# A change to a kernel

A Trainium2 kernel in raw Bass. Each change is traced through the code before it is run; then its result is given, and at the end why.

## The inputs

From the reference program:

~~~python
D_MODEL = 1024
BATCH = 1
SEQ = 256
DEPTH = 1
MLA_HEADS = 8
MLA_Q_RANK = 384
MLA_KV_RANK = 256
MLA_NOPE_DIM = 128
MLA_ROPE_DIM = 64
MLA_V_DIM = D_MODEL // MLA_HEADS
ROPE_THETA = 10000.0
Q_BLOCK = 128
DIL_GROUPS = ((128, 1), (512, 4), (2048, 16))
DIL_HEADS = 8
DIL_HEAD_DIM = D_MODEL // DIL_HEADS
N_DIL_HEADS = len(DIL_GROUPS) * DIL_HEADS
REL_BUCKETS = 32
REL_MAX_DIST = 1024
N_EXPERTS = 16
EC_CAPACITY_FACTOR = 2
D_FF_EXPERT = 2 * D_MODEL
N_BRANCHES = 2
NORM_EPS = 1e-6
NEG_INF = -1e30
COLS_DIL = len(DIL_GROUPS) * 3 * DIL_HEADS * DIL_HEAD_DIM
SPLIT_SIZES = (MLA_Q_RANK, MLA_KV_RANK, MLA_ROPE_DIM, COLS_DIL, N_BRANCHES * D_MODEL)
D_IN = sum(SPLIT_SIZES)
DEPTH_2 = 2
N_MIXERS = 2
N_SSD_LAYERS = (DEPTH_2 + N_MIXERS - 1) // N_MIXERS
N_LRU_LAYERS = DEPTH_2 // N_MIXERS
SSD_EXPAND = 2
SSD_D_INNER = SSD_EXPAND * D_MODEL
SSD_HEADDIM = 64
SSD_HEADS = SSD_D_INNER // SSD_HEADDIM
SSD_GROUPS = 4
SSD_HPG = SSD_HEADS // SSD_GROUPS
SSD_D_STATE = 128
def setup_inputs(seed=0):
    out = dict(first_inputs(seed))
    for name, value in second_inputs(seed + 1).items():
        if name != "x":
            out[name + "_2"] = value
    return out
def setup_inputs(seed=0):
    import zlib
    import numpy as np
    out = dict(_drawn_inputs(seed))
    spreads = {}
    factors = {'g_norm_mix': 6.433,
     'g_q_lat': 8.0,
     'g_kv_lat': 8.0,
     'g_norm_ffn': 3.61,
     'ssd_conv_b_2': 3.615,
     'lru_b_in_2': 2.698,
     'lru_conv_b_2': 2.911,
     'lru_b_gx_2': 26.328,
     'lru_b_ga_2': 46.653,
     'lru_b_out_2': 3.82,
     'ffn_conv_b_2': 4.27}
    for name, (base, spread) in spreads.items():
        noise = np.random.default_rng([zlib.crc32(name.encode()), seed]).standard_normal(out[name].shape)
        drawn = base * np.exp(spread * noise) if base else spread * noise
        out[name] = __import__('jax').numpy.asarray(drawn.astype(out[name].dtype))
    for name, factor in factors.items():
        out[name] = (out[name] * factor).astype(out[name].dtype)
    return out
~~~

## The kernel

This version passes the check below. Parts that the changes do not touch are left out, as marked.

~~~python
import itertools
from contextlib import ExitStack
import concourse.bass as bass
from concourse import mybir
F32 = mybir.dt.float32
BF16 = mybir.dt.bfloat16
I32 = mybir.dt.int32
ALU = mybir.AluOpType
ACT = mybir.ActivationFunctionType
AX = mybir.AxisListType
P = 128
T = 256
TC = T // P
D = 1024
KD = D // P
# ... lines 16 to 18 left out
HEADS, NOPE, ROPE = 8, 128, 64
# ... lines 20 to 24 left out
MLA_SCALE = (NOPE + ROPE) ** -0.5
# ... lines 26 to 67 left out
COL, PIECES, N_TILES = column_map()
EARLY = len(ROW_TILES[0])
CONST = {"ident": (0, 128), "tri": (128, 128), "ones": (256, 128), "after": (384, 128),
         "rot": (512, 128), "iota": (640, 256), "freq": (896, 1), "eps": (897, 1), "token": (898, 1),
# ... lines 72 to 167 left out
def norm_bank(name):
    if name in ("ssd2", "ssd3"):
        return 4
    if name == "mix_post0":
        return 7
    return {"mix1": 7, "lat_kv": 7, "mix_pre0": 2}.get(name, 3)
def norm_list():
# ... lines 175 to 180 left out
    for i, (name, chunks, width) in enumerate(order):
        out[name] = (i, chunks, width, done)
# ... lines 183 to 185 left out
NORM = norm_list()
PRE = ("mix_pre0", "ffn_pre0", "mix_pre1", "ffn_pre1")
POST = ("mix_post0", "ffn_post0", "mix_post1", "ffn_post1")
ADDED = {n: i + 1 for i, n in enumerate(("ffn1", "final", "mix_pre0", "mix_post0", "ffn_pre0", "ffn_post0", "mix_pre1",
                                         "mix_post1", "ffn_pre1", "ffn_post1"))}
SEMS = ["x_loaded", "pos_loaded", "bias_in", "const_loaded", "early_loaded", "small_loaded", "router_in",
        "rows_t", "cols_ready", "x_t", "x_ready", "cond_ready", "ada_row", "ada_col", "mod_ready",
        "dve_chain", "rope_ready", "pos_done", "bias_hot", "bias_dve", "bias_fold", "near_ready", "far_t", "far_bt", "far_ps", "far_hot", "far_out", "far_ready", "sq_ready", "sq_added", "ss_ps",
        "std_ready", "rstd_ready", "h_ready", "h1_act", "h1_dve", "pj_ps", "pj_ev", "rot_ps", "rope_tmp", "rope_out",
        "s_ps", "s_read", "nmx_ready", "p_exp", "rden_ready", "p_norm", "pt_ps", "pt_ev",
        "o_ps", "o_ev", "o_read", "g_ready", "oa_gated", "mix_tmp", "mix_ready", "x1_ps", "x_new", "h2_part",
# ... lines 197 to 203 stand in the diff
        "m_ev", "up_ps", "up_ev", "conv_tmp", "conv_g", "conv_done", "gelu_done", "am_ready", "ly_ps",
        "ly_ready", "lcv_done", "lg_gate_ps", "lsig", "lam_act", "lam_ready",
        "la_act", "lb_chain", "lb_sqrt", "lh_ready", "out_ps", "out_ev", "out_stored", "pads_zero"]
def program(nc, A, out):
    with ExitStack() as ctx:
        def sb(name, n, dt=F32):
            return ctx.enter_context(nc.sbuf_tensor(name, [P, n], dt))
        s = {n: ctx.enter_context(nc.semaphore(n)) for n in SEMS}
        slot_in = [ctx.enter_context(nc.semaphore(f"slot_in{i}")) for i in range(RING_MOE)]
# ... lines 213 to 216 left out
        xT_ = sb("xT", KD * T)
        hT_ = sb("hT", KD * T)
        so_ = sb("so", 2 * KD * T)
        stdt = sb("std", T)
        rstd = sb("rstd", T)
        tiny = sb("tiny", 720)
        PS = ctx.enter_context(nc.psum_tensor("PS", [P, 8, 512], F32))
# ... lines 224 to 226 left out
        ident, ones, tri, after, rot = (cst(n) for n in ("ident", "ones", "tri", "after", "rot"))
        tri_ones = const[:, 128:384]
        iota, freq, eps, token, same_expert, bucket_row = (
            cst(n) for n in ("iota", "freq", "eps", "token", "same_expert", "bucket_row"))
        sq_, oa_ = so_[:, 0:KD * T], so_[:, KD * T:2 * KD * T]
        xT, hT, sq, oaT = (t.rearrange("p (k t) -> p k t", t=T) for t in (xT_[:, :], hT_[:, :], sq_, oa_))
        mixT = sq
        def slot(i, k, n, base=0):
            return arena[:, i * SLOT + base:i * SLOT + base + k * n].rearrange("p (k n) -> p k n", n=n)
# ... lines 236 to 250 left out
        bias = [view(arena, S4 + 1024 * h, 2, 512) for h in range(HEADS)]
# ... lines 252 to 285 left out
        lgT = stdt
# ... lines 287 to 293 left out
        comb = stdt
# ... lines 295 to 347 left out
        def _(sp):
# ... lines 349 to 352 left out
            def at(name, j, k, n, base=0):
                return slot(ST.slots[name][j], k, n, base)
# ... lines 355 to 359 left out
            def load_dil(j):
                for half in range(2):
                    q, i = (2 * j + half) // 9, (2 * j + half) % 9
# ... lines 363 to 429 left out
            sp.wait_ge(s["ss_ps"], NORM["ffn1"][0] + 1)
# ... lines 431 to 486 left out
            for i in range(4):
                half, c = i // 2, i % 2
                sp.wait_ge(s["out_ev"], i + 1)
                sp.dma_start(out[0, c * P:(c + 1) * P, 512 * half:512 * half + 512],
                             xout[:, c, 512 * half:512 * half + 512]).then_inc(s["out_stored"], 16)
            sp.wait_ge(s["out_stored"], 64)
        @block.gpsimd
        def _(pool):
# ... lines 495 to 497 left out
            for layer in range(2):
                pool.wait_ge(s["x_new"], 24 + 16 * layer)
                for i in range(4):
                    pool.memset(fpad[i][:, :, 0:2], 0.0).then_inc(s["pads_zero"], 1)
                if layer == 0:
                    pool.wait_ge(s["x_new"], 32)
                    pool.memset(pads[:, :, 0:3], 0.0).then_inc(s["pads_zero"], 1)
        @block.scalar
        def _(act):
# ... lines 507 to 525 left out
            def squares(name, src, ready, dst=sq, bias_col=None):
                for p in range((NORM[name][1] + 1) // 2):
                    if ready:
                        sem, v = ready(p)
                        act.wait_ge(s[sem], v)
                    n = min(2, NORM[name][1] - 2 * p)
                    if bias_col is None:
                        ins = act.activation(dst[:, 2 * p:2 * p + n, :], src(p, n), ACT.Square)
                    else:
                        for u in range(n):
                            c = bias_col + 2 * p + u
# ... lines 537 to 548 stand in the diff
                    act.wait_ge(s[sem], v)
                act.wait_ge(s["ss_ps"], NORM[name][0])
                squares(name, src, ready, sq, bias_col)
                root(name)
            def x_piece(p, n):
                return xT[:, 2 * p:2 * p + n, :]
            def x_at(end):
                return lambda p: ("x_new", end - KD + 2 * p + 2)
            squares("mix1", x_piece, lambda p: ("x_ready", p + 1))
            root("mix1")
# ... lines 559 to 566 left out
            act.wait_ge(s["h_ready"], 1)
            for k in range(0, KD, 2):
                act.activation(by_class_out(hT[:, k, :]), by_class(sq[:, k, :]), ACT.Identity,
                               bias=mod[:, k:k + 1], scale=A1[:, k:k + 1]).then_inc(s["h1_act"], 1)
# ... lines 571 to 589 left out
            root("lat_q")
            evac(7, gaT[:, 1, :])
            root("lat_kv")
# ... lines 593 to 607 left out
            def exps(a):
# ... lines 609 to 612 left out
                for c in range(TC):
                    src = PS[:, 2 * (a % 2), T * c:T * c + T] if a < 8 else prob[a % 2][:, c, :]
                    act.activation(prob[a % 2][:, c, 0:w], src, ACT.Exp,
                                   bias=nmx[:, a % 2, c:c + 1], scale=MLA_SCALE if a < 8 else 1.0,
# ... lines 617 to 664 left out
            root("ffn1")
            act.activation(tiny[:, 119:120], eps, ACT.Exp)
            act.wait_ge(s["mod_ready"], 5)
            def h2_affine(k):
                act.wait_ge(s["h2_part"], k // 2 + 1)
                act.activation(hT[:, k, :], hT[:, k, :], ACT.Identity, bias=mod[:, 24 + k:25 + k],
                               scale=A2[:, k:k + 1]).then_inc(s["h_ready"], 1)
# ... lines 672 to 679 left out
            for c in range(TC):
                act.activation(lg[:, c, :], PS[:, 1, N_EXP * c:N_EXP * c + N_EXP], ACT.Exp, bias=rmx[:, c:c + 1],
# ... lines 682 to 700 left out
            act.wait_ge(s["ss_ps"], NORM["final"][0])
# ... lines 702 to 705 left out
            for p in range(4):
                for k in (2 * p, 2 * p + 1):
                    c = COL["g_final"] + k
                    ins = act.activation(oaT[:, k, :], xT[:, k, :], ACT.Square, scale=cols[:, c:c + 1])
                ins.then_inc(s["sq_ready"], 1)
            root("final")
            act.wait_ge(s["var_ready"], 2)
            act.wait_ge(s["rstd_ready"], NORM["mix_pre0"][0])
            act.activation(stdt[:, :], var, ACT.Sqrt, bias=eps, scale=1.0 / D).then_inc(s["std_ready"], 1)
# ... lines 715 to 723 left out
            for t in range(4, NX):
                act.wait_ge(*tile_done(s, used, "z_ps", ["ssd_x"], t - 3))
                act.wait_ge(s["cv_done"], t - 3)
                act.activation(pads[:, t % 4, 3:3 + T], PS[:, t % 3, 0:T], ACT.Copy).then_inc(s["xc_ev"], 1)
# ... lines 728 to 730 left out
            def z_copy(t):
                act.wait_ge(*tile_done(s, used, "z_ps", ["ssd_x", "ssd_z"], NX - 3 + t))
                act.activation(zs[:, t, :], PS[:, t % 3, 0:T], ACT.Copy).then_inc(s["z_ready"], 1)
            def group_squares(g):
                act.wait_ge(s["ss_ps"], NORM[f"ssd{g}"][0])
# ... lines 736 to 738 left out
            for i in range(NZ):
# ... lines 740 to 745 left out
                if i % 4 == 2:
                    g = i // 4
                    act.wait_ge(s["z_ready"], 4 * g + 4)
                    act.activation(zs[:, 4 * g:4 * g + 4, :], zs[:, 4 * g:4 * g + 4, :], ACT.Silu
                                   ).then_inc(s["zs_ready"], 1)
                if i % 4 == 0 and i >= 8:
                    root(f"ssd{i // 4 - 2}")
            root("ssd2")
            group_squares(3)
            root("ssd3")
            def post_act(name, bias_col=None):
                b0, r = 0 if name == "mix_post0" else 4, POST.index(name)
                act.wait_ge(s["ss_ps"], NORM[name][0])
# ... lines 759 to 765 stand in the diff
                act.wait_ge(s["pads_zero"], pz)
                def up_copy(i, u, first):
                    fb, nt = u // 4, u % 4
                    n = 8 * i + u + up0
                    if nt < 3:
                        act.wait_ge(s["up_ps"], 6 * i + 3 * fb + nt + 1 + 24 * layer)
                    else:
                        act.wait_ge(used, q0 + 6 * i + 3 * fb + 2)
                    act.wait_ge(s["conv_done"], n + 1)
# ... lines 775 to 790 left out
            act.activation(lam_b, lam_b, ACT.Exp, scale=-1.0).then_inc(s["lam_act"], 1)
# ... lines 792 to 795 left out
            for t in range(NL):
                c = COL["lru_b_in_2"] + NL + t
                if t < 4:
                    act.wait_ge(s["raw_ev"], 4 * PRE.index("mix_pre1") + t + 1)
# ... lines 800 to 804 left out
                act.activation(pads[:, t % 4, 3:3 + T], src, ACT.Identity, bias=cols[:, c:c + 1]
                               ).then_inc(s["ly_ready"], 1)
            def y_tile(t):
                m, c = NL + t, COL["lru_b_in_2"] + t
                act.wait_ge(*tile_done(s, used, "ly_ps", ["lru_in"], m - 3))
                act.activation(yb[:, t, :], PS[:, m % 4, 0:T], ACT.Identity if t < N_Y_GELU else ACT.Gelu_apprx_tanh,
                               bias=cols[:, c:c + 1]).then_inc(s["ly_ready"], 1)
            def gate_act(h):
                act.wait_ge(s["lg_gate_ps"], h + 1)
                for half, (dst, b) in enumerate(((gx, "lru_b_gx_2"), (ga, "lru_b_ga_2"))):
                    act.activation(dst[:, h, :], PS[:, 4 + h % 4, T * half:T * half + T], ACT.Sigmoid,
                                   bias=cols[:, COL[b] + h:COL[b] + h + 1]).then_inc(s["lsig"], 1)
# ... lines 817 to 823 left out
            for h in range(NL):
                act.activation(la[:, h, :], ga[:, h, :], ACT.Exp, scale=lam_c[:, h:h + 1]).then_inc(s["la_act"], 1)
                act.activation(lt[:, h, :], ga[:, h, :], ACT.Tanh, scale=lam_d[:, h:h + 1]).then_inc(s["la_act"], 1)
                if h in (4, 8, 9):
                    y_tile((4, 8, 9).index(h) + 4)
            for h in range(NL):
                act.wait_ge(s["lb_chain"], 2 * h + 2)
                act.activation(lt[:, h, :], lt[:, h, :], ACT.Sqrt).then_inc(s["lb_sqrt"], 1)
# ... lines 832 to 838 left out
            for b in range(4):
                act.wait_ge(s["xr_ps"], b + 1)
                act.activation(xres[:, b // 2, 512 * (b % 2):512 * (b % 2) + 512], PS[:, b, :],
                               ACT.Copy).then_inc(s["xr_ev"], 1)
            post_act("ffn_post1")
            act.wait_ge(s["ss_ps"], NORM["ffn_post1"][0] + 1)
            act.wait_ge(s["rstd_ready"], NORM["ffn_post1"][0])
            act.activation(stdt[:, 0:2].rearrange("p (c o) -> p c o", o=1), PS[:, 4:6, 0:1], ACT.Sqrt, bias=eps,
                           scale=1.0 / D).then_inc(s["std_ready"], 1)
        @block.tensor
        def _(pe):
            def arrived(name, j):
                pe.wait_ge(slot_in[ST.slots[name][j]], ST.need[name][j])
            def tile(dst, pairs, last_sem=None, inc=1, norm=None):
                dsts = dst if isinstance(dst, list) else [dst]
                n = len(pairs) // len(dsts)
                for i, (l, r) in enumerate(pairs):
                    if norm:
                        pe.wait_ge(s["h_ready"], NORM[norm][3] + i + 1)
# ... lines 858 to 861 left out
            def square_sum(name, src):
                _, chunks, _, _ = NORM[name]
                for k in range(chunks):
                    if k % 2 == 0:
                        pe.wait_ge(s["sq_ready"], PIECE0[name] + k // 2 + 1)
                    mm = pe.matmul(PS[:, norm_bank(name), 0:T], ones, src[:, k, :], start=(k == 0),
                                   stop=(k == chunks - 1))
                mm.then_inc(s["ss_ps"], 1)
            def norm_pe(name):
                pe.wait_ge(s["std_ready"], NORM[name][0])
# ... lines 872 to 891 left out
            def ada_rows(j):
# ... lines 893 to 897 left out
                for kk in range(2):
                    k = 2 * jj + kk
                    for q in range(4):
                        mm = pe.matmul(PS[32 * q:32 * q + 32, 7 if g else 6, :],
                                       condT[:, k:k + 1].broadcast_to([P, 32]), w[:, kk, 512 * q:512 * q + 512],
                                       start=(k == 0), stop=(k == KD - 1), skip_group_check=True)
# ... lines 904 to 910 left out
            for j in range(4):
                ada_rows(j)
                if j == 0:
                    pe.wait_ge(s["std_ready"], 1)
# ... lines 915 to 983 left out
            pe.wait_ge(s["h_ready"], 1 + 3)
# ... lines 985 to 998 left out
            pe.wait_ge(s["h_ready"], 1 + 5)
# ... lines 1000 to 1010 left out
            for t in range(34, 38):
                gate_tile(t)
                if t == 34:
                    pe.wait_ge(s["small_loaded"], 16 * (len(PIECES) - EARLY + 4))
                    rows_turn(2, range(1, 4))
                    pe.wait_ge(s["std_ready"], 2)
# ... lines 1017 to 1045 left out
            pe.wait_ge(s["std_ready"], 3)
# ... lines 1047 to 1126 left out
            def last_rows(name, chunks, w, moving, incs, sums=True):
                b0 = 0 if name == "mix_post0" else 4
                for b in range(4):
# ... lines 1130 to 1133 left out
                    mm.then_inc(s["row_ps"], 1)
                if sums:
                    pe.wait_ge(s["std_ready"], NORM[name][0])
                    pe.wait_ge(s["sq_added"], ADDED[name])
                    dst = PS[:, norm_bank(name), 0:T]
                    pe.matmul(dst, ones, sq[:, 0, :], start=True, stop=False, skip_group_check=True).then_inc(used, incs)
                    pe.wait_ge(s["sq_ready"], PIECE0[name] + 4)
                    pe.matmul(dst, ones, sq[:, 6, :], start=False, stop=False, skip_group_check=True)
                    pe.matmul(dst, ones, sq[:, 7, :], start=False, stop=True, skip_group_check=True
                              ).then_inc(s["ss_ps"], 1)
            def out_mm(k, n):
                w = slot(ST.slots["out"][k // 4], 4, D)
                return pe.matmul(PS[:, 4 + n // 2, T * (n % 2):T * (n % 2) + T], w[:, k % 4, P * n:P * n + P],
                                 mixT[:, k, :], start=opens(k == 0, n), stop=(k == 7), skip_group_check=True)
# ... lines 1148 to 1150 left out
            for k in range(6):
# ... lines 1152 to 1160 left out
                if k == 1:
                    pe.wait_ge(s["router_in"], 16)
                    pe.wait_ge(s["wr_ready"], 1)
                    for kk in range(KD):
                        g = kk % 4
                        mm = pe.matmul(PS[32 * g:32 * g + 32, 1, 32:33], wr[:, kk, :], mod[:, 24 + kk:25 + kk],
                                       start=(kk < 4), stop=(kk >= 4), skip_group_check=True)
                    mm.then_inc(s["lgt_ps"], 1)
            def router_part(p):
                for k in (2 * p, 2 * p + 1):
                    pe.wait_ge(s["x_new"], k + 1)
                    g = k % 4
                    mm = pe.matmul(PS[32 * g:32 * g + 32, 0, 0:T], wr2[:, k, :], xT[:, k, :], start=(k < 4),
                                   stop=(k >= 4), skip_group_check=True)
# ... lines 1175 to 1185 left out
            sums = PS[:, norm_bank("ffn1"), 0:T]
            pe.wait_ge(s["sq_added"], ADDED["ffn1"])
            pe.matmul(sums, ones, oaT[:, 0, :], start=True, stop=False, skip_group_check=True)
            router_part(3).then_inc(s["lgt_ps"], 1)
            pe.wait_ge(s["sq_ready"], PIECE0["ffn1"] + 4)
            for k in (6, 7):
                mm = pe.matmul(sums, ones, oaT[:, k, :], start=False, stop=(k == 7), skip_group_check=True)
            mm.then_inc(s["ss_ps"], 1)
            hr = NORM["ffn1"][3]
            def token_turn(b):
                for d in range(4):
                    k = 4 * (b % 2) + d
                    pe.wait_ge(s["h_ready"], hr + k + 1)
                    mm = pe.transpose(PS[:, 4 + b, P * d:P * d + P], hT[:, k, P * (b // 2):P * (b // 2) + P], ident)
                mm.then_inc(s["h2t_ps"], 1)
            pe.wait_ge(s["std_ready"], NORM["ffn1"][0] + 1)
            keep_busy(3)
            pe.wait_ge(s["lgt_ev"], 2)
            for c in range(TC):
                at = slice(N_EXP * c, N_EXP * c + N_EXP)
# ... lines 1206 to 1227 left out
            def expert(e, v0, rounds, first, last=False):
# ... lines 1229 to 1239 left out
                for half in range(2):
                    for pi in range(4):
                        w = slot(panel(4 * half + pi), 2, 2048)
                        for k in range(2):
                            for f in range(4):
                                mm = pe.matmul(PS[32 * f:32 * f + 32, 1 + half, :],
# ... lines 1246 to 1285 left out
                    expert(3 * i + 1 + u, 12 + 12 * u, i, False)
            for u in range(3):
                expert(13 + u, 12 + 12 * u, 4, False, u == 2)
            def added_sum(name, src):
                pe.wait_ge(s["sq_added"], ADDED[name])
                for k in (0, 1, 6, 7):
                    if k == 6:
                        pe.wait_ge(s["sq_ready"], PIECE0[name] + 4)
                    mm = pe.matmul(PS[:, norm_bank(name), 0:T], ones, src[:, k, :], start=(k == 0), stop=(k == 7),
                                   skip_group_check=True)
# ... lines 1296 to 1302 stand in the diff
                                       stop=(k == KD - 1), skip_group_check=True)
                    for norm, src, at in sums:
                        if k == at:
                            added_sum(norm, src)
                return mm
            pe.wait_ge(s["y_acc"], 8 * N_EXP)
            pe.wait_ge(s["std_ready"], NORM["final"][0])
            arrived("ssd_x", 0)
            raw_tiles("mix_pre0", slot(ST.slots["ssd_x"][0], 8, 512),
                      [("final", sq, 2), ("mix_pre0", oaT, 3)]).then_inc(used, ST.incs["ssd_x"][0])
            w = slot(ST.slots["ssd_dt"][0], 8, 32)
            arrived("ssd_dt", 0)
            pe.wait_ge(s["raw_ev"], 1)
# ... lines 1316 to 1328 left out
            def ssd_tile(t):
# ... lines 1330 to 1332 left out
                if 7 <= t < NX + 3:
                    pe.wait_ge(s["xc_ev"], t - 6)
                elif t >= NX + 3:
                    pe.wait_ge(s["z_ready"], t - 2 - NX)
# ... lines 1337 to 1340 left out
                else:
                    mm.then_inc(s["z_ps"], 1)
# ... lines 1343 to 1351 left out
            for j in range(1, 6):
                for n in range(4):
                    ssd_tile(4 * j + n)
                if j == 1:
                    pe.wait_ge(s["raw_ev"], 4)
                if j <= 4:
                    x_turn(j - 1)
                if j == 3:
                    pe.wait_ge(s["da_ready"], 1)
                    pe.matmul(PS[0:64, 7, 0:T], da2[:, 0, :], tri_ones, start=True, stop=False, skip_group_check=True)
                    pe.matmul(PS[0:64, 7, P:T], da2[:, 1, :], tri, start=False, stop=True, skip_group_check=True)
# ... lines 1363 to 1373 left out
            def decay(p):
# ... lines 1375 to 1378 left out
                for u in range(2):
                    h, r = 2 * p + u, slice(32 * u, 32 * u + 32)
# ... lines 1381 to 1384 left out
            def head_out(p):
# ... lines 1386 to 1391 left out
                for u in range(2):
                    h = 2 * p + u
                    pe.matmul(PS[64 * u:64 * u + 64, b, 0:T], xdt[:, 0, 64 * h:64 * h + 64], m[:, u, 0:T],
                              start=True, stop=False, skip_group_check=True)
                for u in range(2):
                    h = 2 * p + u
                    mm = pe.matmul(PS[64 * u:64 * u + 64, b, P:T], xdt[:, 1, 64 * h:64 * h + 64],
                                   m[:, u, T:384], start=False, stop=True, skip_group_check=True)
# ... lines 1400 to 1408 left out
            pe.wait_ge(s["z_ready"], NZ)
            pe.wait_ge(s["std_ready"], NORM["ssd1"][0] + 1)
            hr = NORM["ssd0"][3]
            for k in range(12):
# ... lines 1413 to 1416 left out
                pe.wait_ge(s["h_ready"], hr + k + 1)
                for n in range(KD):
                    mm = pe.matmul(PS[:, n // 2, T * (n % 2):T * (n % 2) + T], w[:, k % 4, P * n:P * n + P],
                                   zs[:, k, :], start=opens(k == 0, n), stop=False, skip_group_check=True)
# ... lines 1421 to 1430 left out
            pe.wait_ge(s["h_ready"], hr + 16)
            last_rows("mix_post0", 4, slot(ST.slots["ssd_out"][3], 4, D), lambda k: zs[:, 12 + k, :],
                      ST.incs["ssd_out"][3])
            def ffn_pe(name, layer, norm):
                q0 = ST.first[name]
                hr = NORM[norm][3]
                pe.wait_ge(slot_in[TAIL_SLOT[0]], ST.need[name][0])
                raw_tiles(norm, slot(TAIL_SLOT[0], 8, 512), [(norm, sq, 5)]).then_inc(used, 1)
                def up_block(i, fb, more):
                    for half in range(2):
                        j = 3 * fb + half
                        if not more and half == 0:
                            continue
                        pe.wait_ge(slot_in[TAIL_SLOT[j]], ST.need[name][j] + 16 * i)
                        for n in range(4):
                            if half == 0:
                                pe.wait_ge(s["up_ev"], 8 * i + 4 * fb + 32 * layer + n - 3)
                            for k in range(KD):
                                if not more and n == 0:
                                    pe.wait_ge(s["h_ready"], hr + k + 1)
                                mm = pe.matmul(PS[:, n, T * half:T * half + T],
                                               slot(TAIL_SLOT[j], 8, 512)[:, k, P * n:P * n + P], hs[:, k, :],
                                               start=(k == 0), stop=(k == KD - 1), skip_group_check=True)
                            if half == 1 and n < 3:
                                mm.then_inc(s["up_ps"], 1)
                        mm.then_inc(used, ST.incs[name][1] if not more and half else 1)
# ... lines 1457 to 1467 left out
                pe.wait_ge(s["raw_ev"], 4 * PRE.index(norm) + 4)
# ... lines 1469 to 1474 left out
                if layer:
                    pe.wait_ge(s["up_ev"], 64)
                    for b in range(4):
# ... lines 1478 to 1480 left out
                        mm.then_inc(s["xr_ps"], 1)
# ... lines 1482 to 1495 left out
            for m in range(4, 2 * NL):
# ... lines 1497 to 1510 left out
                if m == FIRST_GATES:
                    pe.wait_ge(slot_in[g], ST.need["lru_g"][0])
                    pe.wait_ge(s["raw_ev"], 4 * PRE.index("mix_pre1") + 4)
# ... lines 1514 to 1517 left out
            for j in range(2):
                arrived("lru_out", j)
                w = slot(ST.slots["lru_out"][j], 4, D)
                for k in range(4):
                    pe.wait_ge(s["lh_ready"], 4 * j + k + 1)
                    for n in range(KD):
                        mm = pe.matmul(PS[:, 4 + n // 2, T * (n % 2):T * (n % 2) + T], w[:, k, P * n:P * n + P],
                                       xb[:, 4 * j + k, :], start=opens(j == 0 and k == 0, n), stop=False,
                                       skip_group_check=True)
# ... lines 1527 to 1532 left out
            pe.wait_ge(s["m_ev"], 28)
# ... lines 1534 to 1541 left out
            pe.wait_ge(s["xr_ev"], 4)
            for half in range(2):
                pe.wait_ge(s["m_ev"], 28 + 4 * half)
# ... lines 1545 to 1550 left out
        def _(dve):
            counts = {}
            def link(sem, ins):
                counts[sem] = counts.get(sem, 0) + 1
                ins.then_inc(s[sem], 1)
                dve.wait_ge(s[sem], counts[sem])
            def ts(o, i, a, b, f, g=None):
                if g is None:
                    return dve.tensor_scalar(o, i, a, None, f)
                return dve.tensor_scalar(o, i, a, b, f, g)
            def stt(o, i, a, j, f, g, **kw):
                return dve.scalar_tensor_tensor(out=o, in0=i, scalar=a, in1=j, op0=f, op1=g, **kw)
            def tt(o, a, b, f):
                return dve.tensor_tensor(o, a, b, f)
            def rms(name):
                i = NORM[name][0]
                dve.wait_ge(s["std_ready"], i + 1)
                dve.reciprocal(rstd[:, :], stdt[:, :]).then_inc(s["rstd_ready"], 1)
                dve.wait_ge(s["rstd_ready"], i + 1)
# ... lines 1570 to 1588 left out
            ts(ropet, ang, PI_LIM, -PI_LIM, ALU.min, ALU.max).then_inc(s["rope_ready"], 1)
# ... lines 1590 to 1592 left out
            ts(half_turn, half_turn, PI_LIM, -PI_LIM, ALU.min, ALU.max).then_inc(s["rope_ready"], 1)
# ... lines 1594 to 1612 left out
            tt(sq, xT, rstd[:, :].rearrange("p (o t) -> p o t", o=1).broadcast_to([P, KD, T]),
               ALU.mult).then_inc(s["h_ready"], 1)
# ... lines 1615 to 1695 left out
            def norm_dve(name, src, dst, gain, wait=()):
                i, chunks, width, base = NORM[name]
                dve.wait_ge(s["h_ready"], base)
# ... lines 1699 to 1701 left out
                for k in range(chunks):
                    stt(dst(k), src(k), gain(k), rstd[:, :], ALU.mult, ALU.mult).then_inc(s["h_ready"], 1)
# ... lines 1704 to 1725 left out
            def max_part(a):
                p = prob[a % 2]
                dve.wait_ge(s["s_ps"], a + 1)
                if a < 8:
# ... lines 1730 to 1732 left out
                    ts(nmx[:, a % 2, :], mx[:, a % 2, :], -MLA_SCALE, None, ALU.mult).then_inc(s["nmx_ready"], 1)
# ... lines 1734 to 1740 left out
                ts(nmx[:, a % 2, :], mx[:, a % 2, :], -1.0, None, ALU.mult).then_inc(s["nmx_ready"], 1)
            def norm_part(a):
                w = T if a < 8 else 512
                dve.wait_ge(s["p_exp"], 2 * a + 2)
                dve.reciprocal(rden[:, a % 2, :], den[:, a % 2, :]).then_inc(s["rden_ready"], 1)
# ... lines 1746 to 1802 left out
            ts(shift16, same_expert, shift, None, ALU.mult).then_inc(s["lgt_ev"], 1)
            for k in range(KD):
                dve.wait_ge(s["x1_ps"], k // 2 + 1)
                stt(xT[:, k, :], PS[:, 4 + k // 2, T * (k % 2):T * (k % 2) + T], mod[:, 16 + k:17 + k], xT[:, k, :],
                    ALU.mult, ALU.add).then_inc(s["x_new"], 1)
                if k in (3, 5):
                    add_squares("ffn1", oaT, k // 2, True)
            dve.wait_ge(s["h_ready"], NORM["ffn1"][3])
            rms("ffn1")
            dve.wait_ge(s["lgt_ps"], 2)
            tt(lgT[:, :], PS[:, 0, 0:T], rstd[:, :], ALU.mult).then_inc(s["lgt_ev"], 1)
            both = rstd[:, :].rearrange("p (o t) -> p o t", o=1).broadcast_to([P, 2, T])
            dve.wait_ge(s["x_new"], 8)
            def h2_part(p):
                tt(hT[:, 2 * p:2 * p + 2, :], xT[:, 2 * p:2 * p + 2, :], both, ALU.mult).then_inc(s["h2_part"], 1)
# ... lines 1818 to 1820 left out
            ts(rmx, rrec, -1.0, None, ALU.mult).then_inc(s["nrmx_ready"], 1)
# ... lines 1822 to 1849 left out
            ts(sel[:, 0, :], PS[:, 1, :], token, None, ALU.is_equal).then_inc(s["sel_ready"], 1)
            ts(sel[:, 1, :], PS[:, 1, :], -128.0, token, ALU.add, ALU.is_equal).then_inc(s["sel_ready"], 1)
# ... lines 1852 to 1873 left out
            def scale_input(name, scale):
                dve.wait_ge(s["h_ready"], NORM[name][3])
                pair = scale.rearrange("p (o t) -> p o t", o=1).broadcast_to([P, 2, T])
                for p in range(4):
                    tt(hs[:, 2 * p:2 * p + 2, :], hT[:, 2 * p:2 * p + 2, :], pair, ALU.mult).then_inc(s["h_ready"], 2)
            def raw_scale(name, panel, dst, scale):
                dve.wait_ge(used, ST.pos[panel][0] + 1)
                for n in range(4):
                    tt(dst(n), PS[:, 4 + n, 0:T], scale, ALU.mult).then_inc(s["raw_ev"], 1)
                dve.wait_ge(s["raw_ev"], 4 * PRE.index(name) + 4)
            gg = tiny[:, 48:56]
            tt(gg, cols[:, COL["g_final"]:COL["g_final"] + KD], cols[:, COL["norm_mix_pre_2"]:COL["norm_mix_pre_2"] + KD],
               ALU.mult).then_inc(s["var_ready"], 1)
            dve.wait_ge(s["var_ready"], 1)
            for k in range(KD):
# ... lines 1889 to 1891 left out
                ts(hT[:, k, :], xT[:, k, :], gg[:, k:k + 1], None, ALU.mult).then_inc(s["xg_ready"], 1)
# ... lines 1893 to 1897 left out
            rms("final")
            dve.wait_ge(s["ss_ps"], NORM["mix_pre0"][0] + 1)
            link("mix_tmp", tt(var, PS[:, norm_bank("mix_pre0"), 0:T], rstd[:, :], ALU.mult))
            tt(var, var, rstd[:, :], ALU.mult).then_inc(s["var_ready"], 1)
            dve.wait_ge(s["std_ready"], NORM["mix_pre0"][0] + 1)
            dve.reciprocal(rfin, stdt[:, :]).then_inc(s["rstd_ready"], 1)
            dve.wait_ge(s["rstd_ready"], NORM["mix_pre0"][0] + 1)
            link("mix_tmp", tt(rfin, rfin, rstd[:, :], ALU.mult))
            dve.wait_ge(s["xg_ready"], KD)
# ... lines 1907 to 1909 left out
            def conv4(n, src, dst, wname, width, bname, t, chain):
                def tap(j):
                    c = COL[wname] + j * width + t
                    return cols[:, c:c + 1]
                link(chain, ts(dst, src[:, 3:3 + T], tap(3), cols[:, COL[bname] + t:COL[bname] + t + 1],
# ... lines 1915 to 1918 left out
            def log1p_series(z, y, w, sem):
                link(sem, ts(z, y, 2.0, None, ALU.add))
                link(sem, dve.reciprocal(z, z))
                link(sem, tt(z, z, y, ALU.mult))
                link(sem, tt(y, z, z, ALU.mult))
                link(sem, ts(w, y, 1.0 / 17, 1.0 / 15, ALU.mult, ALU.add))
                for n in (13, 11, 9, 7, 5, 3, 1):
                    link(sem, tt(w, w, y, ALU.mult))
                    link(sem, ts(w, w, 1.0 / n, None, ALU.add))
                link(sem, tt(w, w, z, ALU.mult))
                link(sem, ts(w, w, 2.0, None, ALU.mult))
# ... lines 1930 to 1935 left out
            def dt_rest():
                dve.wait_ge(s["dt_act"], 2)
                log1p_series(dt_, dtz, dtw, dc)
                link(dc, ts(dts, dts, 0.0, None, ALU.max))
# ... lines 1940 to 1946 left out
            def x_scaled(k):
                if k == 0:
                    dve.wait_ge(s["sq_ready"], PIECE0["mix_pre0"] + 4)
                stt(xT[:, k, :], xT[:, k, :], gain_of("g_final")(k), rstd[:, :], ALU.mult,
                    ALU.mult).then_inc(s["x_new"], 1)
# ... lines 1952 to 1958 left out
            for t in range(NX):
                if t >= 4:
                    dve.wait_ge(s["xc_ev"], t - 3)
# ... lines 1962 to 1980 left out
            def span(p):
# ... lines 1982 to 1985 left out
                for u in range(2):
                    h = 2 * p + u
                    dve.wait_ge(s["d_ps"], h + 1)
                    ts(em[p % 3][:, u, 0:T], PS[:, 4 + u, 0:T], cs[:, 0, h:h + 1], 0.0, ALU.subtract, ALU.min)
                    ins = ts(em[p % 3][:, u, T:384], PS[:, 4 + u, P:T], cs[:, 1, h:h + 1], 0.0,
# ... lines 1991 to 2021 left out
            def post_gain(name, gain, bias=None):
                base, b0 = NORM[name][3], 0 if name == "mix_post0" else 4
                dve.wait_ge(s["h_ready"], base)
                for k in range(KD):
                    if k % 2 == 0:
                        dve.wait_ge(s["sq_ready"], PIECE0[name] + k // 2 + 1)
                    src = PS[:, b0 + k // 2, T * (k % 2):T * (k % 2) + T]
                    if bias is None:
                        ts(hT[:, k, :], src, gain(k), None, ALU.mult).then_inc(s["m_ev"], 1)
                    else:
                        ts(hT[:, k, :], src, bias(k), gain(k), ALU.add, ALU.mult).then_inc(s["m_ev"], 1)
                    if k in (3, 5):
                        add_squares(name, sq, k // 2, True)
# ... lines 2035 to 2044 stand in the diff
                       ALU.add).then_inc(s["x_new"], 2)
                    dve.wait_ge(s["x_new"], 16 + 8 * r + 2 * p + 2)
                    for k in (2 * p, 2 * p + 1):
                        ts(hT[:, k, :], xT[:, k, :], pre_gain(k), None, ALU.mult).then_inc(s["xg_ready"], 1)
                    if p >= 2:
                        add_squares(pre, sq, p - 1)
                rms(pre)
                dve.wait_ge(s["xg_ready"], 8 * PRE.index(pre) + 8)
                scale_input(pre, rstd[:, :])
            def ffn_dve(name, layer):
# ... lines 2055 to 2059 left out
                raw_scale(f"ffn_pre{layer}", name, lambda n: fpad[n][:, 0, 2:2 + T], rstd[:, :])
                def conv_step(i, u):
                    if u < 8:
# ... lines 2063 to 2066 left out
                        for half in range(2):
                            def col(base, ft=ft, half=half):
                                return cols[:, bass.ds(ft + base + 32 * half, 1)]
                            o, src = fcv[nt][:, half, :], fpad[nt][:, half, :]
                            c0 = 32 * i + 4 * u + 2 * half + 128 * layer
                            ts(o, src[:, 2:2 + T], col(wc + 128), col(bc_), ALU.mult,
# ... lines 2073 to 2077 left out
                            stt(o, src[:, 0:T], col(wc), o, ALU.mult, ALU.add
                                ).then_inc(s[("conv_g", "conv_done")[half]], 1)
# ... lines 2080 to 2097 left out
            link(lc, ts(lam_c, lam, 0.0, None, ALU.min))
            link(lc, tt(lam_c, lam_c, lam_d, ALU.subtract))
            link(lc, ts(lam_a, lam_c, 8.0, None, ALU.mult))
            dve.tensor_copy(lam_c, lam_a).then_inc(s["lam_ready"], 1)
            ts(lam_d, lam_a, -1.0, None, ALU.mult).then_inc(s["lam_ready"], 1)
            ffn_dve("ffn0", 0)
            post_dve("ffn_post0", gain_of("norm_ffn_post_2"), "mix_pre1", gain_of("norm_mix_pre_2", 8))
            raw_scale("mix_pre1", "lru_in", lambda n: pads[:, n, 3:3 + T], rstd[:, :])
# ... lines 2106 to 2109 left out
            for h in range(NL):
                dve.wait_ge(s["lsig"], 2 * h + 1)
                link("mix_tmp", tt(gx[:, h, :], gx[:, h, :], xb[:, h, :], ALU.mult))
# ... lines 2113 to 2120 left out
            for h in range(NL):
                dve.wait_ge(s["lb_sqrt"], h + 1)
                link("mix_tmp", tt(gx[:, h, :], gx[:, h, :], lt[:, h, :], ALU.mult))
                link("mix_tmp", dve.tensor_tensor_scan(ga[:, h, :], la[:, h, :], gx[:, h, :], 0.0, ALU.mult, ALU.add))
# ... lines 2125 to 2132 left out
            dve.wait_ge(s["std_ready"], NORM["ffn_post1"][0] + 1)
            dve.reciprocal(rtok, stdt[:, 0:2]).then_inc(s["r_ready"], 1)
            dve.wait_ge(s["r_ready"], 1)
            for i in range(4):
                half, c = i // 2, i % 2
                dve.wait_ge(s["out_ps"], i + 1)
                at = slice(512 * half, 512 * half + 512)
                stt(xout[:, c, at], PS[:, 2 * c + half, :], rtok[:, c:c + 1], xres[:, c, at], ALU.mult, ALU.add
# ... lines 2141 to 2143 left out
def shape_constants():
# ... lines 2145 to 2164 left out
    put("eps", EPS)
# ... lines 2166 to 2205 left out
~~~

## The check

Each version is built for the chip and then run in the instruction-level simulator with its race detector on. The run must end, and the outputs must be finite and agree with the reference within bounds. A version can fail by a data race, a semaphore race, a deadlock, NaN or inf, wrong values, a read of memory that it has not written, or a refusal by the build. The simulator fills memory that was never written with NaN and refuses most reads of bytes that still belong to an earlier tile.

## Change 1, to the kernel above

~~~diff
--- before.py
+++ after.py
@@ -197,7 +197,7 @@
         "wr_ready", "extra_in", "lgt_ps", "lgt_ev", "lg_ps", "nrmx_ready", "lg_exp", "aff_ready", "aft_ps",
         "h2t_ps", "h2t_ready", "diag_ready", "selb_ps", "sel_ready", "gi_in", "gi_ps", "gi_ready",
         "comb_ready", "xg_ps", "xe_ev", "sg_done", "hd_done", "ht_ps", "ht_ev", "ye_a", "ye_b", "y_ps", "y_acc",
-        "row_ps", "xg_ready", "raw_ev", "var_ready", "xr_ps", "xr_ev", "r_ready", "z_ps", "z_ready", "xc_ev",
+        "row_ps", "half_std", "xg_half", "xg_ready", "raw_ev", "var_ready", "xr_ps", "xr_ev", "r_ready", "z_ps", "z_ready", "xc_ev",
         "cv_done", "xbc_ready", "dt_act", "dt_ready", "xst_ps", "xdt_ready",
         "cb_ps", "cb_ready", "da_ready", "cs_ps", "cs_ready", "d_ps", "d_ready", "e_ready", "m_ready", "yh_ps", "yg_tmp",
         "zs_ready", "yg_ready",
@@ -537,12 +537,16 @@
                             ins = act.activation(dst[:, 2 * p + u, :], src(p, n)[:, u, :], ACT.Square,
                                                  bias=cols[:, c:c + 1])
                     ins.then_inc(s["sq_ready"], 1)
-            def root(name):
+            def root(name, halves=False):
                 i, _, width, _ = NORM[name]
                 act.wait_ge(s["ss_ps"], i + 1)
                 if i:
                     act.wait_ge(s["rstd_ready"], i)
-                act.activation(stdt[:, :], PS[:, norm_bank(name), 0:T], ACT.Sqrt, bias=eps,
+                if halves:
+                    act.activation(stdt[:, 0:P], PS[:, norm_bank(name), 0:P], ACT.Sqrt, bias=eps,
+                                   scale=1.0 / width).then_inc(s["half_std"], 1)
+                tokens = slice(P if halves else 0, T)
+                act.activation(stdt[:, tokens], PS[:, norm_bank(name), tokens], ACT.Sqrt, bias=eps,
                                scale=1.0 / width).then_inc(s["std_ready"], 1)
             def norm_act(name, src, ready, first=(), bias_col=None):
                 for sem, v in first:
@@ -759,7 +763,7 @@
                 squares(name, lambda p, n: PS[:, b0 + p, :].rearrange("p (a b) -> p a b", a=2),
                         lambda p: ("row_ps", 4 * r + p + 1), sq, bias_col)
                 if name != "ffn_post1":
-                    root(name)
+                    root(name, True)
             def ffn_act(name, layer):
                 q0 = ST.first[name]
                 up0, pz = 32 * layer, 1 + 4 + (5 * layer)
@@ -1296,7 +1300,18 @@
                 mm.then_inc(s["ss_ps"], 1)
             def raw_tiles(name, w, sums):
                 r = PRE.index(name)
-                for k in range(KD):
+                if r:
+                    for half in range(2):
+                        tokens = slice(P * half, P * half + P)
+                        for k in range(2):
+                            if half == 0:
+                                pe.wait_ge(s["xg_half"], 2 * (r - 1) + k + 1)
+                            else:
+                                pe.wait_ge(s["xg_ready"], 8 * r + k + 1)
+                            for n in range(4):
+                                pe.matmul(PS[:, 4 + n, tokens], w[:, k, P * n:P * n + P], hT[:, k, tokens],
+                                          start=(k == 0 and half == 0), stop=False, skip_group_check=True)
+                for k in range(2 if r else 0, KD):
                     pe.wait_ge(s["xg_ready"], 8 * r + k + 1)
                     for n in range(4):
                         mm = pe.matmul(PS[:, 4 + n, 0:T], w[:, k, P * n:P * n + P], hT[:, k, :], start=(k == 0),
@@ -2035,10 +2050,33 @@
             def post_dve(name, gain, pre, pre_gain, bias=None):
                 base, r = NORM[name][3], POST.index(name)
                 post_gain(name, gain, bias)
-                rms(name)
-                dve.wait_ge(s["m_ev"], 8 * r + 8)
                 both = rstd[:, :].rearrange("p (o t) -> p o t", o=1).broadcast_to([P, 2, T])
-                for p in range(4):
+                for half in range(2):
+                    tokens = slice(P * half, P * half + P)
+                    if half == 0:
+                        dve.wait_ge(s["half_std"], r + 1)
+                        link("mix_tmp", dve.reciprocal(rstd[:, tokens], stdt[:, tokens]))
+                        dve.wait_ge(s["m_ev"], 8 * r + 8)
+                    else:
+                        dve.wait_ge(s["std_ready"], NORM[name][0] + 1)
+                        dve.reciprocal(rstd[:, tokens], stdt[:, tokens]).then_inc(s["rstd_ready"], 1)
+                        dve.wait_ge(s["rstd_ready"], NORM[name][0] + 1)
+                    scaled = tt(hT[:, 0:2, tokens], hT[:, 0:2, tokens], both[:, :, tokens], ALU.mult)
+                    if half == 0:
+                        link("mix_tmp", scaled)
+                    else:
+                        scaled.then_inc(s["h_ready"], 2)
+                        dve.wait_ge(s["h_ready"], base + 2)
+                    added = tt(xT[:, 0:2, tokens], xT[:, 0:2, tokens], hT[:, 0:2, tokens], ALU.add)
+                    if half == 0:
+                        link("mix_tmp", added)
+                    else:
+                        added.then_inc(s["x_new"], 2)
+                        dve.wait_ge(s["x_new"], 16 + 8 * r + 2)
+                    for k in range(2):
+                        ts(hT[:, k, tokens], xT[:, k, tokens], pre_gain(k), None, ALU.mult
+                           ).then_inc(s[("xg_half", "xg_ready")[half]], 1)
+                for p in range(1, 4):
                     tt(hT[:, 2 * p:2 * p + 2, :], hT[:, 2 * p:2 * p + 2, :], both, ALU.mult).then_inc(s["h_ready"], 2)
                     dve.wait_ge(s["h_ready"], base + 2 * p + 2)
                     tt(xT[:, 2 * p:2 * p + 2, :], xT[:, 2 * p:2 * p + 2, :], hT[:, 2 * p:2 * p + 2, :],
~~~

### Trace

1. The diff, hunk by hunk.
 - SEMS: adds `half_std` and `xg_half`.
 - `root(name, halves)`: splits the Sqrt into `stdt[:, 0:P]` (inc `half_std`) and `stdt[:, P:T]` (inc `std_ready`). Both read `PS[:, norm_bank(name), ...]`.
 - `post_act`: calls `root(name, True)` for mix_post0, ffn_post0 and mix_post1.
 - `raw_tiles`: for r = 1, 2, 3, chunks k = 0, 1 run by token half into banks 4..7, the first half gated by `xg_half`. The loop then starts at k = 2.
 - `post_dve`: chunks 0, 1 of `hT` and `xT`, and `rstd`, are processed by half; p = 1..3 as before.

2. Semaphore counts. `half_std` is incremented once per post norm in POST order, and DVE waits for r+1 with r = 0, 1, 2, giving 1, 2, 3. `xg_half` gets two increments per post norm. PE uses PRE index r = 1, 2, 3 and waits for 2*(r-1)+k+1: 1, 2, then 3, 4, then 5, 6. `xg_ready` gets two from half 1 and six from p = 1..3, so still 8 per norm; the first PE half-1 wait at r = 1 is 9 and 10. `x_new` receives 2 at half 1 plus 6, total 8; `h_ready` likewise. `rstd_ready` and `std_ready` each get one per norm, as before. Counts agree.

3. Can the halves deadlock? ACT issues both Sqrts in a row after `ss_ps` and the old `rstd_ready`. DVE needs `half_std`, then `std_ready`; neither depends on the new PE work. PE waits only on DVE. The `(norm, sq, 5)` sum still falls inside k = 2..7. No cycle shows.

4. Accumulation bits. For n = 0..3 the first matmul, k = 0 and half = 0, has `start=True` on bank 4+n, columns 0:128. The Trainium skill's PSUM page states that such a matmul clears the bits of the whole 2 KiB bank in the written quadrants. Half 1, k = 0 has `start=False`: columns 128:256 have clear bits, so it overwrites; k = 1 adds. Then k = 2..7 at full width have `start=(k == 0)` false and add. Each column gets eight chunks once. The values are right.

5. `stdt` and `rstd`. Is half 0 of `stdt` overwritten by the next root before DVE reads it? The next root waits for this norm's `rstd_ready`, which comes from the second reciprocal, issued after the first was waited out through `link("mix_tmp", ...)`. Closed. The first reciprocal writes `rstd[:, 0:128]` while ACT writes `stdt[:, 128:256]`: different tensors, and DVE waits for `std_ready` before reading that half. `both` at p = 1..3 is read after the `rstd_ready` wait and the earlier link, so both halves are there.

6. `hT` and `xT`. Half 0: scale, link, add, link, then two `ts` with `xg_half`. PE reads `hT[:, k, 0:128]` after `xg_half`; later DVE writes to chunks 0, 1 touch only 128:256. PE half 1 reads after `xg_ready` 8r+k+1. `hs` scaling reads `hT` after `xg_ready` 8r+8, whose increments come from later instructions on the same strictly FIFO queue. The m_ev wait stands before the first scale, so the `post_gain` writes have landed. The squares wait on `x_new`, which is incremented only after half 1 and after the linked half 0. Closed.

7. PSUM readers of banks 4..7. What may still be reading there when PE passes `xg_half`? For ffn_post0 and mix_post1, `b0` is 4, so `post_gain` reads banks 4..7; DVE waits for `m_ev` 8r+8 before anything that raises `xg_half`. ACT squares of those banks precede `ss_ps`, hence `half_std`. The norm bank of these two falls to the default 3, outside 4..7. Ordered.

8. mix_post0 differs. Its rows are in banks 0..3, but `if name == "mix_post0": return 7`, so `root` reads bank 7. ACT issues:
 - Sqrt of `PS[:, 7, 0:128]`, inc `half_std`;
 - Sqrt of `PS[:, 7, 128:256]`, inc `std_ready`.
 PE, in `raw_tiles("ffn_pre0")` with r = 1, waits `xg_half` >= 1 and issues n = 0..3; n = 3 writes `PS[:, 7, 0:128]` with `start=True`. Does any wait put the second Sqrt before this write?

9. Trace that order. `xg_half` = 1 comes from the DVE `ts`, after links, after `half_std` >= 1 and `m_ev` >= 8. The DVE wait on `std_ready` stands in the `half == 1` branch, after both half-0 `ts`. So `xg_half` carries only the first Sqrt. On PE, `last_rows` waits `std_ready >= NORM["mix_post0"][0]`, which is the previous norm's; then `ss_ps` is raised, which is what lets this root start. `ffn_pe` shows only `slot_in[TAIL_SLOT[0]]`, a weight load, before `raw_tiles`. The `added_sum` waits come at k = 5. The lines left out of `last_rows` precede the `ss_ps` matmul, so a wait there for this root's end would never be met.

10. Before the change, PE waited `xg_ready` 8r+1, which followed `rms(name)` and so `std_ready`; that wait covered the whole bank read. Now half 0's bank-7 writes, k = 0 and k = 1, are unordered with the second Sqrt. The bytes are disjoint, columns 0:128 against 128:256, but the skill's PSUM page says a TensorE write and a ScalarE read in one bank and quadrant collide even at disjoint columns, with wrong reads. Half 1's writes to 128:256 follow `xg_ready`, after `std_ready`, so those bytes themselves are not overwritten early.

11. In likely timing the second Sqrt follows the first at once while DVE runs several linked operations, so actual overlap is improbable; the missing order is present on every schedule, though, and the detector judges order. Operands are legal: fp32 ACT reads from PSUM, SBUF operands on DVE.

12. Forecast: counts, values and SBUF order hold. The fault is the unordered pair on bank 7 at mix_post0, ACT's second Sqrt against PE's first-half `ffn_pre0` matmuls, a PSUM bank conflict. The remaining doubt is whether disjoint columns of one bank are reported.

Verdict before the run: it fails with a data race (chance of passing: 20 in 100).

### Result

The version failed with a data race.

~~~text
PsumBankConflict: PSUM bank conflict (core 0): PE WRITE(PS) and the earlier Activation READ(PS) both use PSUM bank 7, partitions 0-31, and nothing orders them: the earlier instruction is Activation instruction #423 and engine PE is only synchronized with Activation instructions through #422.
Prior Instruction I-1520 : ACT Activation out=[dt.float32@std_set+128:[[256, 128], [1, 128]]] in=[dt.float32@PS_set+3712:[[4096, 128], [1, 128]], dt.float32@const_set+897:[[916, 128], [1, 1]], 0.0009765625, 0] func=ActivationFunctionType.Sqrt  update:S[std_ready]++1
Current Instruction I-5616 :  PE Matmult out=[dt.float32@PS_set+3584:[[4096, 128], [1, 128]]] in=[dt.float32@hT_set:[[2048, 128], [1, 128]], dt.float32@arena_set+8576:[[45552, 128], [1, 128]]] start_tensor_calc=True stop_tensor_calc=False tile_size=(128, 128) tile_position=(0, 0) 
~~~

## Trying a fix

Step 10 found this fault: Activation #423 (I-1520, out `std_set+128`, inc `std_ready`) is the second Sqrt, and I-5616, out `PS_set+3584`, is the n = 3 first-half matmul on bank 7. PE lacks a `std_ready` wait before that write; banks 4 to 6 need none.

~~~diff
--- before.py
+++ after.py
@@ -1310,4 +1310,6 @@
                                 pe.wait_ge(s["xg_ready"], 8 * r + k + 1)
                             for n in range(4):
+                                if half == 0 and k == 0 and norm_bank(POST[r - 1]) == 4 + n:
+                                    pe.wait_ge(s["std_ready"], NORM[POST[r - 1]][0] + 1)
                                 pe.matmul(PS[:, 4 + n, tokens], w[:, k, P * n:P * n + P], hT[:, k, tokens],
                                           start=(k == 0 and half == 0), stop=False, skip_group_check=True)
~~~

The wait holds only for r = 1, n = 3, since the other two post norms use bank 3. It asks for the count that `post_dve` already awaits, raised by the second Sqrt, so both reads of bank 7 precede the write. The root depends on an earlier `ss_ps`, so no cycle arises, and no count changes. The remaining risk is a second fault behind the first, in left-out lines or in the half-width accumulation. Chance of passing: 88 in 100.

The patched version passed the check.

The pass bears out, in the simulator, that this wait supplies the missing order, the second bank-7 read before the first-half n = 3 write, since `xg_half` already orders the first read; the patched version was not run on a chip. It cures the fault and keeps the split. It gives up only the overlap of that matmul, and of the PE work queued behind it, with the second Sqrt; the n = 0 to 2 matmuls of k = 0 still start on `xg_half`. No other printed place needs the wait.

## Why change 1 failed

The deciding rule is the Trainium skill's PSUM page: order two engines by bank and quadrant, even at disjoint columns. Before the change `xg_ready` came after `rms(name)`, whose `std_ready` wait covered the single Sqrt and so the whole read of the bank. A run on a chip would go wrong if the two overlapped: for such pairs the page measured `PSUM_COLLISION` and wrong reads. The failing version was not run on a chip.

The trace in hindsight. The forecast was right. Steps 8 and 9 decided it, and both hold: bank 7 for "mix_post0", and `xg_half` carrying only the first Sqrt. The result settles step 12's doubt: disjoint columns of one bank are reported. Step 11's "actual overlap is improbable" is a timing guess, not run. Step 9's remark on the left-out lines of `last_rows` rests on their place before the `ss_ps` matmul. The patched version differs from the failing one by a single conditional wait, so its pass supports the trace's counts and SBUF orders in the simulator.

To carry over. When a PSUM read is split into halves with separate semaphores, check that every access by another engine to that bank and quadrant, read or write, is ordered against each half's read, because disjoint columns of one bank and quadrant still conflict.
